# A change to a kernel

A Trainium2 kernel in raw Bass. Each change is traced through the code before it is run; then its result is given, and at the end why.

## The inputs

From the reference program:

~~~python
D_MODEL = 1024
BATCH = 1
SEQ = 512
DEPTH = 1
DEC_BATCH = 8
DEC_SEQ = 8
PAST_LEN = 1024
PAGE_SIZE = 128
HEAD_DIM = 64
N_HEADS = D_MODEL // (2 * HEAD_DIM)
N_KV_HEADS = N_HEADS // 2
KV_GROUP = N_HEADS // N_KV_HEADS
ATTN_WIDTH = N_HEADS * HEAD_DIM
KV_WIDTH = N_KV_HEADS * HEAD_DIM
N_IDX_HEADS = 8
IDX_DIM = 64
TOPK_MAX = 256
Q_BLOCK = 128
ROPE_THETA = 10000.0
POOL_WINDOWS = (2, 4, 8, 16)
N_POOL_GROUPS = len(POOL_WINDOWS)
POOL_WIDTH = D_MODEL // 2
POOL_GROUP = POOL_WIDTH // N_POOL_GROUPS
POOL_HIST = max(POOL_WINDOWS) - 1
N_GROUPS = 4
EXPERTS_PER_GROUP = 8
N_EXPERTS = N_GROUPS * EXPERTS_PER_GROUP
TOP_K = 2
D_EXPERT = D_MODEL // 2
MOE_BLOCK = 128
RMS_EPS = 1e-6
SEGMENTS = (ATTN_WIDTH, KV_WIDTH, KV_WIDTH, N_IDX_HEADS * IDX_DIM, IDX_DIM, N_IDX_HEADS,
            POOL_WIDTH, D_MODEL, D_MODEL)
PROJ_WIDTH = sum(SEGMENTS)
kernel_name = 'dsa_pool_gated_hmoe_step'
~~~

The reference program's inputs, by name, type and shape:

~~~text
x_prompt: float32 [1, 512, 1024]
x_sample: float32 [8, 8, 1024]
cache_k: float32 [1, 80, 128, 4, 64]
cache_v: float32 [1, 80, 128, 4, 64]
cache_idx_k: float32 [1, 80, 128, 64]
state_pool: float32 [1, 8, 15, 512]
page_table: int32 [8, 8]
attn_norm_g: float32 [1, 1024]
w_in: float32 [1, 1024, 4168]
w_pool: float32 [1, 4, 128, 128]
pool_scale: float32 [1, 512]
w_branch_attn: float32 [1, 512, 1024]
w_branch_pool: float32 [1, 512, 1024]
w_out: float32 [1, 1024, 1024]
ffn_norm_g: float32 [1, 1024]
w_router_group: float32 [1, 1024, 4]
b_router_group: float32 [1, 4]
w_router_expert: float32 [1, 1024, 32]
b_router_expert: float32 [1, 32]
w_exp_gate: float32 [1, 32, 1024, 512]
w_exp_up: float32 [1, 32, 1024, 512]
w_exp_down: float32 [1, 32, 512, 1024]
final_norm_g: float32 [1024]
~~~

## The kernel

This version passes the check below. Parts that the changes do not touch are left out, as marked.

~~~python
import numpy as np
from contextlib import ExitStack
import concourse.bass as bass
from concourse import mybir
F32 = mybir.dt.float32
BF16 = mybir.dt.bfloat16
I32 = mybir.dt.int32
ALU = mybir.AluOpType
ACT = mybir.ActivationFunctionType
AX = mybir.AxisListType.X
P = 128
D = 1024
KD = D // P
SEQ, DB, DS = 512, 8, 8
NS = DB * DS
NT = SEQ + NS
# ... lines 17 to 22 left out
TILES = 5
# ... lines 24 to 30 left out
EG, EPG = 4, 8
NE = EG * EPG
DE = D // 2
KE = DE // P
CAP = 64
MAXB = -(-NT // CAP)
NB = MAXB - 1
FIRST = NE * CAP
SLOTS = NE * CAP * MAXB
ABSENT = 1 << 16
NEG = 1e30
# ... lines 42 to 53 left out
def constants():
# ... lines 55 to 93 left out
    parts["iota"] = np.tile(np.arange(max(NE, CAP)), (P, 1))
# ... lines 95 to 105 left out
    where, at = {}, 0
# ... lines 107 to 110 left out
def program(nc, consts, where, x_prompt, x_sample, cache_k, cache_v, cache_idx_k, state_pool, page_table,
# ... lines 112 to 132 left out
    with ctx:
        AW = 53200
        arena = ctx.enter_context(nc.sbuf_tensor("arena", [P, AW], F32))
# ... lines 136 to 140 left out
        def at(off, *dims, rows=P):
            n = int(np.prod(dims))
            assert off + n <= AW, (off, dims)
            v = arena[0:rows, off:off + n]
            if len(dims) == 2:
                return v.rearrange("p (a b) -> p a b", b=dims[1])
            if len(dims) == 3:
                return v.rearrange("p (a b c) -> p a b c", b=dims[1], c=dims[2])
            return v
        def const(name, rows=P):
            o, n = where[name]
            return arena[0:rows, o:o + n]
        def bank(b, n=512, rows=slice(0, P), at0=0):
            return psum[rows, b * 512 + at0:b * 512 + at0 + n]
# ... lines 155 to 174 left out
        ss2, rt2, rstd2 = stats[:, 35:40], stats[:, 40:45], stats[:, 45:50]
# ... lines 176 to 251 left out
        pgw = at(SMALL + P, P, rows=DB)
# ... lines 253 to 256 left out
        o = SMALL
        SG = o
        sgB = [at(o + k * NT, NT) for k in range(KD)]
        assert SG + KD * NT <= GAR
# ... lines 261 to 267 stand in the diff
        assert where["newcausal"][0] >= BANDS + 4 * DE and where["newcausal"][0] + D <= where["tri"][0]
        RT = o
        t32 = [at(o + j * 160, TILES, NE) for j in range(6)]; o += 960
        gmax, least, top1, top2, vdf, vex, gw, s1, s2, w1, w2, w_lo, w_hi, r1, r2, w_early, w_late = (at(o + j * TILES, TILES) for j in range(17)); o += 17 * TILES
        ghot, gsh, gex = (at(o + j * TILES * EG, TILES, EG) for j in range(3)); o += 3 * TILES * EG
        ab = at(o, 80).bitcast(BF16).rearrange("p (t e) -> p t e", e=NE); o += 80
        dest = arena[:, o:o + 2 * TILES].bitcast(I32).rearrange("p (k t) -> p k t", t=TILES); o += 2 * TILES
# ... lines 275 to 280 stand in the diff
        rbias = at(o, EG + NE); o += EG + NE
        lg = at(o, TILES, EG + NE); o += TILES * (EG + NE)
        signed = at(o, TILES, NE); o += TILES * NE
        assert o <= SG + 128 + 5 * D + 512
        W1 = SMALL - 12288
        assert W1 - D >= XNT + 4096 and SG + 128 + 5 * D <= GAR
        wg2 = at(XNT, KD, DE)
        o = SG + 128
        xs2 = [at(o, D), at(W1 - D, D)]
        xn2 = [at(o + D + s * D, D) for s in range(2)]
        xn2T = [at(o + 3 * D + s * D, KD, P) for s in range(2)]
# ... lines 292 to 296 left out
        xT = [at(o + s * 512, KD // 2, P) for s in range(2)]; o += 1024
# ... lines 298 to 303 left out
        sidx2 = arena[:, o:o + 2].bitcast(I32); o += 2
        sidx = [sidx2[:, s:s + 1] for s in range(2)]
        syid = [arena[:, o + s:o + s + 1].bitcast(I32) for s in range(2)]; o += 2
        rowx, rowy = at(o, NE), at(o + NE, NE); o += 2 * NE
# ... lines 308 to 320 left out
        y_d = nc.dram_tensor("y_d", (SLOTS, D), F32, kind="Internal").ap()
        y_halves = y_d.rearrange("r (h n) -> (r h) n", h=2)
        ident = const("ident")
        tab3 = {n: const(n).rearrange("p (t c) -> p t c", c=HALF) for n in ("cos", "nsin", "sin")}
        band = {n: const(n).rearrange("p (g c) -> p g c", g=NG)
                for n in ("bandcur", "bandprev", "bandfirst", "bandnew", "bandhist")}
        dmask = const("dmask").rearrange("p (b c) -> p b c", c=NS)
        expand_f = const("expand", NS)
        S = {n: sem(n) for n in ("""
            const_in tab_in const2_in page_in pg_wide gain_in gain_t wqi_in hist_in wpool_in vnew_in late_in st_ready
            gi_ready sq_done rt_done dg_ready xt_done xn_ready
            jp je ki_roped rope_done tp te qs_zero wr_zero
            wi_done wl_ready is_done rl_ready acc_done ss_done ss_relu sw_done acc_ev
# ... lines 334 to 340 stand in the diff
        s_y = [sem(f"y_rows_in{i}") for i in range(TILES)]
        s_res = sem("resid_in")
        s_ring = [sem(f"ring_in{s}") for s in range(2)]
        s_rs = [sem(f"roped_stored{s}") for s in range(2)]
# ... lines 345 to 347 left out
        s_xst = [sem(f"xn2_stored{s}") for s in range(2)]
        M = [{n: sem(f"{n}{s}") for n in
              ("xg_in xt_done xt_ev gu_done silu h_ready "
# ... lines 351 to 354 left out
        OV, N0 = M[0], NE // 2
# ... lines 356 to 375 left out
        stored = {s: 0 for s in range(2)}
# ... lines 377 to 381 left out
        def stores_done(eng):
# ... lines 383 to 385 left out
            for s in range(2):
                eng.wait_ge(s_rs[s], stored[s])
        block = ctx.enter_context(nc.Block())
        @block.sync
        def _(sp):
# ... lines 391 to 417 left out
            sp.dma_start(y_d[0:FIRST, :].rearrange("(p r) (h n) -> p (r h) n", p=P, h=2),
                         zrow.unsqueeze(1).to_broadcast([P, 2 * FIRST // P, 512])).then_inc(S["fill_out"], 16)
# ... lines 420 to 423 left out
            for s in range(2):
                sp.wait_ge(s_rs[s], stored[s])
# ... lines 426 to 431 left out
            sp.wait_ge(S["att_all"], 1)
            stores_done(sp)
            load_ring(8)
            sp.wait_ge(S["gs_done"], len(gb_raw))
# ... lines 436 to 442 stand in the diff
                sp.dma_start(wr[:, :, 0:EG], w_router_group[0].rearrange("(k p) n -> p k n", p=P)).then_inc(S["late_in"], 16)
                sp.dma_start(wr[:, :, EG:EG + NE], w_router_expert[0].rearrange("(k p) n -> p k n", p=P)).then_inc(S["late_in"], 16)
            g_v = w_exp_gate[0].rearrange("e (p k) n -> e p (k n)", k=KD)
            u_v = w_exp_up[0].rearrange("e (p k) n -> e p (k n)", k=KD)
# ... lines 447 to 460 left out
            def load_down(e, j):
                sp.dma_start(by_half(wd[j]), d_v[bass.ds(e, 1), :, :].squeeze(0)).then_inc(s_wd[j], 16)
            def load_six(i, skip=0):
                for c in range(skip, 6):
# ... lines 465 to 468 left out
                    load_down(6 * i + c, c % 3)
            load_gate_up(0, 0)
            load_down(0, 0)
# ... lines 472 to 475 left out
            sp.wait_ge(S["h_done"], TILES)
            sp.dma_start(flat(wu[1]), u_v[1]).then_inc(s_gu[1], 16)
            load_down(1, 1)
            sp.wait_ge(s_xst[0], 48)
# ... lines 480 to 487 stand in the diff
                if half:
                    sp.wait_ge(M[0]["gu_done"], 1)
                else:
                    sp.wait_ge(S["first_half"], 1)
# ... lines 492 to 494 left out
            sp.wait_ge(M[0]["y_done"], 1)
            load_down(3, 0)
# ... lines 497 to 512 left out
            over = sp.value_load(flag[0:1, 0:1], min_val=0, max_val=NT)
            with sp.If(over > CAP):
                sp.wait_ge(S["y_comb"], TILES)
                with sp.Fori(0, NE) as e:
                    sp.wait_ge(OV["y_done"], e * NB + N0)
# ... lines 518 to 528 left out
        def _(pe):
# ... lines 530 to 608 left out
            def index_prompt(j):
                i = QI_ORDER[j]
                L = P * (i + 1)
                for k in range(NI // 2):
# ... lines 613 to 617 left out
                    for a in range(2):
                        rows = slice(64 * a, 64 * a + 64)
# ... lines 620 to 659 left out
            for bp in range(DB // 2):
# ... lines 661 to 663 left out
                for b2 in range(2):
                    for par in range(2):
                        rows = slice(64 * par, 64 * par + 64)
# ... lines 667 to 735 left out
            t0 = tn[0]
            for n in range(1, PRE):
                gate_part(n, 0, KD)
            for u in range(U + 2):
                if u < U:
# ... lines 741 to 745 left out
                    for a in range(2):
                        rows = slice(64 * a, 64 * a + 64)
# ... lines 748 to 775 left out
            for bp in range(DB // 2):
# ... lines 777 to 814 left out
                for r in range(RP):
                    for b2 in range(2):
                        rows = slice(64 * b2, 64 * b2 + 64)
                        pe.matmul(bank(7, 256, rows), probsT[:, r, rows], vb[:, b2, r * 256:(r + 1) * 256],
                                  start=(r == 0), stop=False)
                for b2 in range(2):
                    rows = slice(64 * b2, 64 * b2 + 64)
# ... lines 822 to 844 left out
            for p3 in range(3):
# ... lines 846 to 848 left out
                for m in range((EARLY - 24) // 2 if p3 == 0 else 0, 4):
                    for hh in range(2):
                        tc = slice(HN * hh, HN * hh + HN)
                        if p3 == 0:
# ... lines 853 to 855 left out
                            last.then_inc(S["g_done"], 1)
                            g_evac("gate_ev")
                        else:
                            for br, src in enumerate((attnT, poT)):
# ... lines 860 to 862 left out
                                last.then_inc(S["g_done"], 1)
                                g_evac("br_ev")
            ring_ready(R_OUT)
            pe.wait_ge(S["m_done"], KD * 2)
            pe.wait_ge(S["late_in"], 80)
            def out_proj(i, half):
                if i >= 2 and half == 0:
                    pe.wait_ge(S["h_add"], i - 1)
# ... lines 871 to 879 left out
                if half:
                    last.then_inc(S["h_done"], 1)
            def turn_2(i):
                r = rows_of(i)
                pe.wait_ge(S["h_add"], i + 1)
                for half in range(2):
                    g = 2 * i + half
                    if g >= 2:
                        pe.wait_ge(S["x2e"], g - 1)
# ... lines 889 to 891 left out
                    last.then_inc(S["x2t"], 1)
            def route(i):
                r = rows_of(i)
                pe.wait_ge(S["x2e"], 2 * i + 2)
                if i >= 2:
                    pe.wait_ge(S["r_add"], i - 1)
                for k in range(KD):
                    last = pe.matmul(bank(2 + i % 2, P, slice(0, r)), xn2T[i % 2][:, k, 0:r], wr[:, k, :], start=(k == 0), stop=(k == KD - 1))
                last.then_inc(S["r_done"], 1)
# ... lines 901 to 912 left out
            route(TILES - 2)
            turn_2(TILES - 1)
            route(TILES - 1)
            pe.wait_ge(S["tri_ready"], 1)
# ... lines 917 to 923 stand in the diff
                for j in range(min(i, TILES - 1) + 1):
                    lhs = trib if j == i else oneb
                    last = pe.matmul(bank(4, NE, at0=i * NE), lhs, ab[:, j, :], start=(i == TILES and j == 0), stop=(j == min(i, TILES - 1)))
            last.then_inc(S["rank_done"], 1)
            keep_busy(7, 2, resid[:, 0, 0:512])
            pe.wait_ge(S["oh_ready"], 1)
            for i in range(TILES):
                for k in range(2):
                    for half in range(2):
                        last = pe.matmul(bank(5, NE, slice(CAP * half, CAP * half + CAP)), onehot[:, i, k, :], t32[5 * k][:, i, :],
                                         start=(i == 0 and k == 0), stop=(i == TILES - 1 and k == 1))
            last.then_inc(S["tok_done"], 1)
            def turn_x(m, s, n):
# ... lines 937 to 940 left out
                last.then_inc(m["xt_done"], 1)
            def gate_up(m, s, n, j=0, halves=None, first=False):
                pe.wait_ge(m["xt_ev"], n + 1)
                for k in range(KD):
# ... lines 945 to 947 left out
                    for q in range(2):
                        rows, cut = slice(CAP * q, CAP * q + CAP), slice(256 * q, 256 * q + 256)
# ... lines 950 to 972 left out
            def expert(i, c, last=False, first=False):
                s, j = c % 2, c % 3
                m, n, use = M[s], 3 * i + c // 2, 2 * i + c // 3 + 1
                if last:
                    pe.wait_ge(S["part_in"], 64 + 32 * s)
                    gate_up(m, s, n, j, GU_STEP[j] * use)
                else:
                    if first and c == 3:
                        pe.wait_ge(S["part_in"], 32)
                    pe.wait_ge(s_gu[j], GU_STEP[j] * use)
                    gate_up(m, s, n, j, first=first and c == 0)
                if not (last and s):
                    turn_x(M[1 - s], 1 - s, n + s)
                turn_h(m, s, n)
                pe.wait_ge(s_wd[j], 16 * use)
                down(m, s, n, j)
# ... lines 989 to 999 left out
            over = pe.value_load(flag[0:1, 0:1], min_val=0, max_val=NT)
# ... lines 1001 to 1014 left out
        def _(act):
# ... lines 1016 to 1131 left out
            for i in range(TILES):
# ... lines 1133 to 1135 left out
                if split_rows(i, 512):
                    act.copy(unat[0:r, i, 0:256], bank(b, 256, slice(0, r)))
                    act.copy(unat[0:r, i, 256:512], bank(b, 256, slice(r, 2 * r))).then_inc(S["je"], 1)
                else:
                    act.copy(unat[0:r, i, :], bank(b, 512, slice(0, r))).then_inc(S["je"], 1)
                if i == 0:
                    k_turned(PT_TILES)
            for i in range(TILES):
                r = rows_of(i)
                act.wait_ge(S["dt_done"], i + 1)
                act.copy(dT[:, :, i * P:i * P + r], bank(4 + i % 2).rearrange("p (g t) -> p g t", t=P)[:, :, 0:r]).then_inc(S["dt_ev"], 1)
            for g in range(NG):
                act.wait_ge(S["po_done"], g + 1)
                act.activation(poT[:, g, 0:SEQ], bank(6 + g % 2), ACT.Copy, scale=pscale[:, g:g + 1])
                act.activation(poT[:, g, SEQ:NT], bank(4 + g % 2, NS), ACT.Copy, scale=pscale[:, g:g + 1]).then_inc(S["po_ev"], 1)
            for n in range(PRE):
                act.wait_ge(S["g_done"], n + 1)
                act.copy(sgA[n // 2][:, HN * (n % 2):HN * (n % 2) + HN], bank(2 + n % 2, HN)).then_inc(S["raw_ev"], 1)
            units = [(i, k) for i in range(PT_TILES) for k in range(NH // 2)]
            U = len(units)
            for u in range(U + 2):
# ... lines 1157 to 1170 left out
                if u >= 2:
                    i, k = units[u - 2]
                    act.wait_ge(S["pv_done"], u - 1)
                    act.copy(attnT[:, k, i * P:(i + 1) * P], bank(6 + (u - 2) % 2, P)).then_inc(S["ot_ev"], 1)
            act.wait_ge(S["pv_done"], U)
            for bp in range(DB // 2):
# ... lines 1177 to 1183 left out
                act.activation(probs, psum[:, 4 * 512:4 * 512 + LS], ACT.Exp, bias=snmax, scale=SCALE, accum_out=ssum).then_inc(S["sex_done"], 1)
# ... lines 1185 to 1193 left out
                act.activation(onat, bank(7, 256), ACT.Copy, scale=srec).then_inc(S["son_done"], 1)
            stores_done(act)
            act.wait_ge(S["raw_ev"], EARLY)
            act.wait_ge(S["son_done"], DB // 2)
            for k in range(len(gb_raw)):
                act.activation(sgB[k], gb_raw[k], ACT.Sigmoid).then_inc(S["gs_done"], 1)
            for k in range(KD):
                act.activation(sgA[k], sgA[k], ACT.Sigmoid).then_inc(S["gs_done"], 1)
            for n in range(EARLY, 32):
                act.wait_ge(S["g_done"], n + 1)
                act.activation(sgB[(n - 16) // 2][:, HN * (n % 2):HN * (n % 2) + HN], bank(4 + (n - EARLY) % 4, HN), ACT.Sigmoid).then_inc(S["gate_ev"], 1)
# ... lines 1205 to 1240 stand in the diff
            act.wait_ge(S["flag_ready"], 1)
            over = act.value_load(flag[0:1, 0:1], min_val=0, max_val=NT)
            with act.If(over > CAP):
# ... lines 1244 to 1250 stand in the diff
                act.nop()
            act.activation(warm, eps, ACT.Sqrt)
            for i in range(TILES):
                r = rows_of(i)
# ... lines 1255 to 1258 left out
                act.activation(psum[0:r, b:b + D], resid[0:r, i, :], ACT.Square, accum_out=ss3[0:r, i:i + 1]).then_inc(S["sq3"], 1)
                act.wait_ge(S["sq3"], i + 1)
                act.activation(rt3[0:r, i:i + 1], ss3[0:r, i:i + 1], ACT.Sqrt, bias=eps[0:r], scale=1.0 / D).then_inc(S["rt3"], 1)
        @block.vector
        def _(dve):
            chain = [0]
            def link(ins):
                chain[0] += 1
                ins.then_inc(S["dvc"], 1)
                dve.wait_ge(S["dvc"], chain[0])
# ... lines 1269 to 1274 left out
            dve.tensor_copy(pgw.rearrange("b (j g) -> b j g", g=GR), pgi.unsqueeze(2).to_broadcast([DB, NPAGE, GR])).then_inc(S["pg_wide"], 1)
            dve.wait_ge(S["gain_t"], 2)
            dve.tensor_scalar(gidx, bank(3, DB), float(GR), const("lane"), ALU.mult, ALU.add).then_inc(S["gi_ready"], 1)
            def scaled_ident(i):
                dve.wait_ge(S["rt_done"], i + 1)
                link(dve.reciprocal(rstd1[:, i:i + 1], rt1[:, i:i + 1]))
                if i >= 2:
                    dve.wait_ge(S["xt_done"], 2 * (i - 1))
# ... lines 1283 to 1285 left out
            for g in range(2 * TILES):
                i, half = g // 2, g % 2
                r = rows_of(i)
                dve.wait_ge(S["xt_done"], g + 1)
                dve.tensor_tensor(xnT[:, 4 * half:4 * half + 4, i * P:i * P + r], bank(g % 2).rearrange("p (k t) -> p k t", t=P)[:, :, 0:r],
                                  gain1[:, 4 * half:4 * half + 4].unsqueeze(2).to_broadcast([P, 4, r]), ALU.mult).then_inc(S["xn_ready"], 1)
# ... lines 1292 to 1308 left out
            dve.tensor_tensor(wl, dmask, bank(6, NS).unsqueeze(1).to_broadcast([P, DB // 2, NS]), ALU.mult).then_inc(S["wl_ready"], 1)
# ... lines 1310 to 1372 left out
                dve.tensor_copy(dst[:, cols_h], bank(2 + n % 2 if n < SAMPLE_G else 2, HN)).then_inc(S["raw_ev"], 1)
# ... lines 1374 to 1419 left out
            for mg in range(2):
                dve.wait_ge(S["gs_done"], KD + len(gb_raw))
                if mg:
                    dve.wait_ge(S["gate_ev"], 32 - EARLY)
                for m in range(4):
                    for hh in range(2):
                        a, b = (t[4 * mg + m][:, HN * hh:HN * hh + HN] for t in (sgA, sgB))
                        for v in (a, b):
                            dve.wait_ge(S["g_done"], 32 + n + 1)
                            dve.tensor_tensor(v, bank(4 + (32 - EARLY + n) % 4, HN), v, ALU.mult).then_inc(S["br_ev"], 1)
                            n += 1
                        dve.wait_ge(S["br_ev"], n)
                        dve.tensor_tensor(a, a, b, ALU.add).then_inc(S["m_done"], 1)
            stores_done(dve)
            dve.memset(lg, 0.0)
            def add_residual(i):
                r = rows_of(i)
                dve.wait_ge(S["h_done"], i + 1)
                b = (4 + 2 * (i % 2)) * 512
                if i == PT_TILES:
                    dve.tensor_tensor(resid[0:r, i, 0:512], bank(4, 512, slice(0, r)), resid[0:r, i, 0:512], ALU.add)
                    dve.tensor_tensor(resid[0:r, i, 512:D], bank(4, 512, slice(r, 2 * r)), resid[0:r, i, 512:D], ALU.add).then_inc(S["h_add"], 1)
                else:
                    dve.tensor_tensor(resid[0:r, i, :], psum[0:r, b:b + D], resid[0:r, i, :], ALU.add).then_inc(S["h_add"], 1)
            def take_turned(i):
                r = rows_of(i)
                for half in range(2):
                    g = 2 * i + half
                    dve.wait_ge(S["x2t"], g + 1)
                    if i >= 2:
                        dve.wait_ge(S["r_done"], i - 1)
                    dve.tensor_tensor(xn2T[i % 2][:, 4 * half:4 * half + 4, 0:r], bank(g % 2).rearrange("p (k t) -> p k t", t=P)[:, :, 0:r],
                                      gain2[:, 4 * half:4 * half + 4].unsqueeze(2).to_broadcast([P, 4, r]), ALU.mult).then_inc(S["x2e"], 1)
                dve.wait_ge(S["rt2"], i + 1)
                dve.reciprocal(rstd2[0:r, i:i + 1], rt2[0:r, i:i + 1]).then_inc(S["rs2"], 1)
            def take_logits(i):
                r = rows_of(i)
                dve.wait_ge(S["rs2"], i + 1)
                dve.wait_ge(S["r_done"], i + 1)
                dve.scalar_tensor_tensor(lg[0:r, i, :], bank(2 + i % 2, EG + NE, slice(0, r)), rstd2[0:r, i:i + 1], rbias[0:r, :],
                                         ALU.mult, ALU.add).then_inc(S["r_add"], 1)
            dve.tensor_tensor(signed, const("valid").unsqueeze(2).to_broadcast([P, TILES, NE]),
                              const("sign").unsqueeze(1).to_broadcast([P, TILES, NE]), ALU.mult)
            dve.tensor_copy(lastb, const("last"))
            dve.tensor_copy(trib, const("tri"))
            dve.memset(oneb, 1.0).then_inc(S["tri_ready"], 1)
# ... lines 1466 to 1475 stand in the diff
                add_residual(i)
            take_logits(TILES - 2)
# ... lines 1478 to 1508 stand in the diff
            link(dve.tensor_tensor(t32[2], rank, t32[4], ALU.mult))
            dve.tensor_reduce(r1, t32[1], AX, ALU.add)
            link(dve.tensor_reduce(r2, t32[2], AX, ALU.add))
            for k, r in enumerate((r1, r2)):
                ins = dve.tensor_tensor(onehot[:, :, k, :], iota[:, 0:CAP].unsqueeze(1).to_broadcast([P, TILES, CAP]),
                                        r.unsqueeze(2).to_broadcast([P, TILES, CAP]), ALU.is_equal)
            ins.then_inc(S["oh_ready"], 1)
            dve.wait_ge(S["oh_ready"], 1)
            for hot, r, sl in ((t32[3], r1, s1), (t32[4], r2, s2)):
                dve.tensor_tensor(t32[1], hot, const("base").unsqueeze(1).to_broadcast(over_e), ALU.mult)
                link(dve.tensor_tensor(t32[2], hot, const("jump").unsqueeze(1).to_broadcast(over_e), ALU.mult))
# ... lines 1520 to 1542 stand in the diff
            link(dve.tensor_tensor(gw, gw, gmax, ALU.mult))
            link(dve.reciprocal(w1, gw))
            link(dve.tensor_tensor(w2, w1, vex, ALU.mult))
            link(dve.tensor_tensor(top1, s1, s2, ALU.is_lt))
            link(dve.tensor_scalar(top2, top1, -1.0, 1.0, ALU.mult, ALU.add))
            for w, first, second in ((w_lo, top1, top2), (w_hi, top2, top1)):
                link(dve.tensor_tensor(gw, w1, first, ALU.mult))
                link(dve.tensor_tensor(gmax, w2, second, ALU.mult))
                link(dve.tensor_tensor(w, gw, gmax, ALU.add))
            link(dve.tensor_tensor(gw, s1, s2, ALU.min))
            link(dve.scalar_tensor_tensor(w_early, gw, FIRST - CAP - 0.5, w_lo, ALU.is_lt, ALU.mult))
            link(dve.tensor_tensor(w_late, w_lo, w_early, ALU.subtract))
# ... lines 1555 to 1562 stand in the diff
                dve.tensor_copy(yo[s], bank(4 + s)).then_inc(m["y_ev"], 1)
            def add_rows(i, k, w):
                r = rows_of(i)
                return dve.scalar_tensor_tensor(resid[0:r, i, :], yg[i][k][0:r, :], w[0:r, i:i + 1], resid[0:r, i, :], ALU.mult, ALU.add)
            for s in range(2):
                expert(M[s], s, 0)
            with dve.Fori(1, NE // 2 - 1) as i:
                for s in range(2):
                    expert(M[s], s, i, 16 * i)
            expert(M[0], 0, NE // 2 - 1, 16 * (NE // 2 - 1))
            expert_h(M[1], 1, NE // 2 - 1)
            for i in range(TILES):
                dve.wait_ge(s_y[i], 16)
                add_rows(i, 0, w_early).then_inc(S["y_comb"], 1)
            dve.wait_ge(S["y_comb"], TILES)
            dve.wait_ge(S["flag_ready"], 1)
# ... lines 1579 to 1585 stand in the diff
                link(last)
            with dve.Else():
                dve.nop()
            def final(i):
                r = rows_of(i)
                if i == 0:
                    dve.wait_ge(S["late_in"], 96)
# ... lines 1593 to 1595 left out
                dve.scalar_tensor_tensor(yout[i][0:r, :], resid[0:r, i, :], rstd3[0:r, i:i + 1], fgrow[0:r, :], ALU.mult, ALU.mult).then_inc(S["fin_ready"], 1)
# ... lines 1597 to 1603 left out
        def _(pool):
            chain = [0]
            def link(ins):
                chain[0] += 1
                ins.then_inc(S["plc"], 1)
                pool.wait_ge(S["plc"], chain[0])
# ... lines 1610 to 1710 left out
                last.then_inc(S["knew_ev"], 1)
            pool.wait_ge(S["att_all"], 1)
            stores_done(pool)
            pool.memset(wr, 0.0).then_inc(S["wr_zero"], 1)
# ... lines 1715 to 1726 stand in the diff
            pool.wait_ge(s_xst[1], 32)
            pool.wait_ge(S["fill_out"], 32)
            pool.memset(xg[0], 0.0)
            link(pool.memset(xg[1], 0.0))
            pool.wait_ge(S["tok_out"], 1)
            for e in range(2):
                gather_x(e, M[e]["xg_in"])
            pool.wait_ge(S["tok_out"], 2)
            with pool.Fori(1, NE // 2) as i:
                for s in range(2):
                    pool.wait_ge(M[s]["xt_done"], i)
                    pool.tensor_copy(sidx[s], rowx[:, bass.ds(2 * i + s, 1)]).then_inc(S["sidx_set"], 1)
# ... lines 1739 to 1741 left out
                    pool.wait_ge(M[s]["y_ev"], i)
                    pool.sem_inc(S["passed"], 1)
                    pool.tensor_copy(syid[s], rowy[:, bass.ds(2 * i + s - 2, 1)]).then_inc(S["sidx_set"], 1)
# ... lines 1745 to 1747 left out
            def rows_last(s):
                pool.wait_ge(M[s]["y_st"], 16 * (NE // 2 - 1))
                pool.tensor_copy(syid[s], rowy[:, NE - 2 + s:NE - 1 + s]).then_inc(S["sidx_set"], 1)
                pool.wait_ge(S["sidx_set"], 2 * NE - 3 + s)
            def store_last(s):
                pool.wait_ge(M[s]["y_ev"], NE // 2)
# ... lines 1754 to 1758 left out
            pool.wait_ge(M[0]["y_st"], 16 * (NE // 2))
            pool.wait_ge(M[1]["y_st"], 16 * (NE // 2 - 1))
            for i in range(TILES):
                r = rows_of(i)
                pool.indirect_dma_start(yg[i][0][0:r, :], None, y_d[0:FIRST - CAP, :], bass.IndirectOffsetOnAxis(ap=dest[0:r, 0, i:i + 1], axis=0),
                                        bounds_check=FIRST - CAP - 1, oob_is_err=False).then_inc(s_y[i], 16)
            store_last(1)
            pool.wait_ge(S["flag_ready"], 1)
            over = pool.value_load(flag[0:1, 0:1], min_val=0, max_val=NT)
# ... lines 1768 to 1773 left out
            with pool.If(over > CAP):
                for s in range(2):
                    pool.wait_ge(M[s]["y_st"], 16 * (NE // 2))
                    pool.wait_ge(M[s]["y_done"], NE // 2)
# ... lines 1778 to 1791 left out
                with pool.Fori(0, NE) as e:
                    with pool.Fori(0, NB) as b:
                        n = e * NB + b
                        pool.wait_ge(OV["xt_done"], n + N0)
                        for half in range(2):
                            pool.dma_start(oslot[CAP * half:CAP * half + CAP, :], tab_d[bass.ds(n * CAP + FIRST, CAP), :]).then_inc(S["sidx_in"], 16)
                        pool.wait_ge(S["sidx_in"], 32 * n + 32)
                        pool.sem_inc(S["passed"], 1)
                        pool.tensor_scalar(orow, oslot, float(ABSENT), 2.0, ALU.min, ALU.mult).then_inc(S["sidx_set"], 1)
                        pool.wait_ge(S["sidx_set"], 2 * NE - 1 + 2 * n)
                        pool.sem_inc(S["passed"], 1)
                        pool.tensor_scalar(sidx[0], orow, const("half"), None, ALU.add).then_inc(S["sidx_set"], 1)
# ... lines 1804 to 1806 left out
                        pool.wait_ge(OV["y_ev"], n + N0 + 1)
                        pool.sem_inc(S["passed"], 1)
                        rows = y_d[bass.ds(n * CAP + FIRST, CAP), :]
                        for half in range(2):
                            pool.dma_start(rows[:, 512 * half:512 * half + 512], yo[0][64 * half:64 * half + 64, :]).then_inc(OV["y_st"], 16)
                pool.wait_ge(OV["y_st"], 32 * (N0 + NE * NB) - 16 * N0)
# ... lines 1813 to 1815 left out
            with pool.Else():
                pool.wait_ge(M[1]["y_st"], 16 * (NE // 2))
# ... lines 1818 to 1823 left out
def kernel(**inputs):
# ... lines 1825 to 1831 left out
    ins = [nc.dram_tensor(n, a.shape, mybir.dt.from_np(a.dtype), kind="ExternalInput").ap() for n, a in arrays.items()]
# ... lines 1833 to 1836 left out
~~~

## The check

Each version is built for the chip and then run in the instruction-level simulator with its race detector on. The run must end, and the outputs must be finite and agree with the reference within bounds. A version can fail by a data race, a semaphore race, a deadlock, NaN or inf, wrong values, a read of memory that it has not written, or a refusal by the build. The simulator fills memory that was never written with NaN and refuses most reads of bytes that still belong to an earlier tile. The race detector takes semaphore waits and drains, with what follows from them, as order. Queue order serves between TensorE's matmuls and transposes, except in the row-tile case below; on another engine it does not order a compute instruction's write after an earlier compute instruction's read, whatever the distance. It also counts as data races, when nothing orders them, two engines on one PSUM bank and 32-partition quadrant, reads included; two matmuls from different row tiles of one tiling mode into one bank and quadrant; and two Pool instructions in which different Q7 cores both read or both write the same 16 partitions, the cores being counted from each operand's start partition. A wait on an engine's compute instruction covers its earlier compute instructions. Most reads of SBUF or PSUM bytes last written under another tensor's name are refused, padding included.

## Change 1, to the kernel above

~~~diff
--- before.py
+++ after.py
@@ -261,7 +261,7 @@
         o = GAR + 4 * NT
         W0 = max(o, SG + 7000); o = W0 + 12288
         W2D = o
-        g2row, wr = at(W2D + D, D), at(W2D + 2 * D, KD, P); o += 4 * D
+        wr = at(W2D + 2 * D, KD, P); o += 4 * D
         assert W2D + 2 * D >= ZB and KD * P == D
         resid = at(o, TILES, D); o += TILES * D
         fgrow = at(where["newcausal"][0], D)
@@ -275,6 +275,7 @@
         toki = arena[:, o:o + TILES].bitcast(I32); o += TILES
         lastb = at(o, NE // 2).bitcast(BF16); o += NE // 2
         pmax = at(o, TILES); o += TILES
+        g2cols = at(o, KD); o += KD
         flag = arena[:, o:o + 1].bitcast(I32); o += 1
         assert o <= AW - 512, o
         o = SG + 128 + 5 * D
@@ -334,7 +335,7 @@
             ki_out v_out u_out fill_out dt_done dt_ev po_done po_ev
             lg_done ml_done mx_done ex_done pn_done pv_done ot_ev mask_s ebf_ready
             sl_done smx_done sex_done srec_done spv_done son_done sot_done sot_ev knew_ev att_all
-            g_done raw_ev gs_done gate_ev br_ev m_done h_done h_add sq2 rt2 rs2 xs2_r x2t x2e xn2_r r_done r_add
+            g_done raw_ev gs_done gate_ev br_ev m_done h_done h_add sq2 rt2 rs2 x2t x2e xn2_r r_done r_add
             gexp_in gexp_out tri_ready a_ready rank_done flag_ready zero_st zero_w dest_ready sc_st
             y_comb sq3 rt3 rs3 fin_ready y_out part_in sidx_set oh_ready tok_done tok_out sidx_in dvc plc passed first_half""").split()}
         s_x = [sem(f"x_in{i}") for i in range(TILES)]
@@ -436,7 +437,7 @@
             for i in range(TILES):
                 sp.dma_start(resid[0:rows_of(i), i, :], x_rows[i]).then_inc(s_res, 16)
             with nc.allow_non_contiguous_dma(reason="router weights and rows for all partitions"):
-                sp.dma_start(g2row, ffn_norm_g.to_broadcast([P, D])).then_inc(S["late_in"], 16)
+                sp.dma_start(g2cols, ffn_norm_g[0].rearrange("(p k) -> p k", k=KD)).then_inc(S["late_in"], 16)
                 sp.dma_start(rbias[:, 0:EG], b_router_group.to_broadcast([P, EG])).then_inc(S["late_in"], 16)
                 sp.dma_start(rbias[:, EG:], b_router_expert.to_broadcast([P, NE])).then_inc(S["late_in"], 16)
                 sp.wait_ge(S["wr_zero"], 1)
@@ -480,8 +481,9 @@
             sp.wait_ge(s_xst[1], 32)
             sp.dma_start(flat(wu2[0]), u_v[2, :, 0:4 * DE]).then_inc(s_gu[2], 16)
             sp.dma_start(flat(wu2[1]), u_v[2, :, 4 * DE:]).then_inc(s_gu[2], 16)
+            sp.wait_ge(S["r_done"], TILES)
+            load_down(2, 2)
             sp.wait_ge(M[1]["xg_in"], 16)
-            load_down(2, 2)
             sp.wait_ge(S["late_in"], 80)
             sp.dma_start(fgrow, final_norm_g.unsqueeze(0).to_broadcast([P, D])).then_inc(S["late_in"], 16)
             for half in range(2):
@@ -917,7 +919,7 @@
             pe.wait_ge(S["h_add"], TILES)
             pe.matmul(bank(4, NE), oneb, lastb, start=True, stop=False)
             keep_busy(7, 7, resid[:, 0, 0:512])
-            pe.wait_ge(S["a_ready"], 1)
+            pe.wait_ge(S["a_ready"], 2)
             for i in range(TILES + 1):
                 if 0 < i < TILES:
                     pe.matmul(bank(4, NE, at0=i * NE), oneb, lastb, start=True, stop=False)
@@ -1205,36 +1207,31 @@
             for i in range(TILES):
                 r = rows_of(i)
                 act.wait_ge(S["h_add"], i + 1)
-                if i >= 2:
-                    act.wait_ge(S["xn2_r"], i - 1)
                 act.activation(xs2[i % 2][0:r, :], resid[0:r, i, :], ACT.Square, accum_out=ss2[0:r, i:i + 1]).then_inc(S["sq2"], 1)
                 act.wait_ge(S["sq2"], i + 1)
                 act.activation(rt2[0:r, i:i + 1], ss2[0:r, i:i + 1], ACT.Sqrt, bias=eps[0:r], scale=1.0 / D).then_inc(S["rt2"], 1)
                 act.wait_ge(S["rs2"], i + 1)
-                act.activation(xs2[i % 2][0:r, :], resid[0:r, i, :], ACT.Copy, scale=rstd2[0:r, i:i + 1]).then_inc(S["xs2_r"], 1)
+                if i >= 2:
+                    act.wait_ge(s_xst[i % 2], 16 * (i // 2))
+                act.activation(xn2[i % 2][0:r, :].rearrange("r (h p t) -> r p h t", h=2, t=4), resid[0:r, i, :].rearrange("r (p h t) -> r p h t", h=2, t=4),
+                               ACT.Copy, scale=rstd2[0:r, i:i + 1]).then_inc(S["xn2_r"], 1)
             for n, (src, dst) in enumerate(((gsh, gex), (vdf, vex))):
                 act.wait_ge(S["gexp_in"], n + 1)
                 act.activation(dst, src, ACT.Exp).then_inc(S["gexp_out"], 1)
-            def take_x(m, s, n):
-                act.wait_ge(m["xt_done"], n + 1)
-                act.copy(xT[s].rearrange("p k t -> p (k t)"), bank(0)).then_inc(m["xt_ev"], 1)
             def silu(m, s, n):
                 act.wait_ge(m["gu_done"], n + 1)
                 act.activation(sg[s], bank(2 + s, DE // 2), ACT.Silu).then_inc(m["silu"], 1)
             def take_h(m, s, n):
                 act.wait_ge(m["ht_done"], n + 1)
                 act.copy(hT[s].rearrange("p k t -> p (k t)"), bank(1, KE * CAP)).then_inc(m["ht_ev"], 1)
-            def expert_pair(i, last_pair=False):
+            def expert_pair(i):
                 for s in range(2):
                     silu(M[s], s, i)
-                    if not (last_pair and s == 1):
-                        take_x(M[1 - s], 1 - s, i + s)
                     take_h(M[s], s, i)
-            take_x(M[0], 0, 0)
             expert_pair(0)
             with act.Fori(1, NE // 2 - 1) as i:
                 expert_pair(i)
-            expert_pair(NE // 2 - 1, True)
+            expert_pair(NE // 2 - 1)
             act.wait_ge(M[1]["y_done"], NE // 2)
             act.wait_ge(M[1]["y_st"], 16 * (NE // 2 - 1))
             act.copy(yo[1], bank(5)).then_inc(M[1]["y_ev"], 1)
@@ -1244,7 +1241,6 @@
                 with act.Fori(0, NE) as e:
                     with act.Fori(0, NB) as b:
                         n = e * NB + b + N0
-                        take_x(OV, 0, n)
                         silu(OV, 0, n)
                         take_h(OV, 0, n)
             with act.Else():
@@ -1466,10 +1462,48 @@
             dve.tensor_copy(toki, const("tok")).then_inc(S["tri_ready"], 1)
             dve.wait_ge(s_res, 16 * TILES)
             dve.wait_ge(S["late_in"], 80)
+            iota = const("iota")
+            def first_of(v, n, top, hot, a, b, low):
+                shape = [P, v.shape[1], n]
+                def over(x):
+                    return x.unsqueeze(2).to_broadcast(shape)
+                link(dve.tensor_reduce(top, v, AX, ALU.max))
+                link(dve.tensor_tensor(a, v, over(top), ALU.is_equal))
+                link(dve.scalar_tensor_tensor(b, a, -64.0, iota[:, 0:n].unsqueeze(1).to_broadcast(shape), ALU.mult, ALU.add))
+                link(dve.tensor_reduce(low, b, AX, ALU.min))
+                link(dve.tensor_tensor(hot, b, over(low), ALU.is_equal))
+            def choose(t0, t1):
+                ts, n = slice(t0, t1), t1 - t0
+                over_e = [P, n, NE]
+                gl, el = lg[:, ts, 0:EG], lg[:, ts, EG:]
+                gm, gh, low, best, second = gmax[:, ts], ghot[:, ts, :], least[:, ts], top1[:, ts], top2[:, ts]
+                a, b, v, hot1, hot2, row2 = (t[:, ts, :] for t in t32)
+                first_of(gl, EG, gm, gh, a[:, :, 0:EG], b[:, :, 0:EG], low)
+                ins = dve.tensor_tensor(gsh[:, ts, :], gl, gm.unsqueeze(2).to_broadcast([P, n, EG]), ALU.subtract)
+                if t1 == TILES:
+                    ins.then_inc(S["gexp_in"], 1)
+                link(dve.tensor_scalar(gh, gh, NEG, -NEG, ALU.mult, ALU.add))
+                link(dve.tensor_tensor(v.rearrange("p t (g e) -> p t g e", e=EPG), el.rearrange("p t (g e) -> p t g e", e=EPG),
+                                       gh.unsqueeze(3).to_broadcast([P, n, EG, EPG]), ALU.add))
+                first_of(v, NE, best, hot1, a, b, low)
+                link(dve.scalar_tensor_tensor(v, hot1, -2 * NEG, v, ALU.mult, ALU.add))
+                first_of(v, NE, second, hot2, a, b, low)
+                ins = dve.tensor_tensor(vdf[:, ts], second, best, ALU.subtract)
+                if t1 == TILES:
+                    ins.then_inc(S["gexp_in"], 1)
+                link(dve.tensor_tensor(a, hot1, hot2, ALU.add))
+                dve.tensor_tensor(ab[:, ts, :], a, signed[:, ts, :], ALU.mult).then_inc(S["a_ready"], 1)
+                dve.wait_ge(S["a_ready"], 2 if t1 == TILES else 1)
+                rows = const("rowx")[:, ts].unsqueeze(2).to_broadcast(over_e)
+                dve.tensor_tensor(a, hot1, rows, ALU.mult)
+                dve.tensor_tensor(row2, hot2, rows, ALU.mult)
+            FIRST_TILES = 2
             add_residual(0)
             add_residual(1)
             for i in range(2, TILES):
                 take_turned(i - 2)
+                if i == TILES - 1:
+                    choose(0, FIRST_TILES)
                 take_logits(i - 2)
                 if i == TILES - 1:
                     take_turned(i - 1)
@@ -1478,31 +1512,8 @@
             take_turned(TILES - 1)
             take_logits(TILES - 1)
             dve.wait_ge(S["r_add"], TILES)
-            iota = const("iota")
-            def first_of(v, n, top, hot, a, b):
-                def over(x):
-                    return x.unsqueeze(2).to_broadcast([P, TILES, n])
-                link(dve.tensor_reduce(top, v, AX, ALU.max))
-                link(dve.tensor_tensor(a, v, over(top), ALU.is_equal))
-                link(dve.scalar_tensor_tensor(b, a, -64.0, iota[:, 0:n].unsqueeze(1).to_broadcast([P, TILES, n]), ALU.mult, ALU.add))
-                link(dve.tensor_reduce(least, b, AX, ALU.min))
-                link(dve.tensor_tensor(hot, b, over(least), ALU.is_equal))
-            gl, el = lg[:, :, 0:EG], lg[:, :, EG:]
-            first_of(gl, EG, gmax, ghot, t32[0][:, :, 0:EG], t32[1][:, :, 0:EG])
-            dve.tensor_tensor(gsh, gl, gmax.unsqueeze(2).to_broadcast([P, TILES, EG]), ALU.subtract).then_inc(S["gexp_in"], 1)
-            link(dve.tensor_scalar(ghot, ghot, NEG, -NEG, ALU.mult, ALU.add))
-            link(dve.tensor_tensor(t32[2].rearrange("p t (g e) -> p t g e", e=EPG), el.rearrange("p t (g e) -> p t g e", e=EPG),
-                                   ghot.unsqueeze(3).to_broadcast([P, TILES, EG, EPG]), ALU.add))
-            first_of(t32[2], NE, top1, t32[3], t32[0], t32[1])
-            link(dve.scalar_tensor_tensor(t32[2], t32[3], -2 * NEG, t32[2], ALU.mult, ALU.add))
-            first_of(t32[2], NE, top2, t32[4], t32[0], t32[1])
-            dve.tensor_tensor(vdf, top2, top1, ALU.subtract).then_inc(S["gexp_in"], 1)
-            link(dve.tensor_tensor(t32[0], t32[3], t32[4], ALU.add))
-            dve.tensor_tensor(ab, t32[0], signed, ALU.mult).then_inc(S["a_ready"], 1)
+            choose(FIRST_TILES, TILES)
             over_e = [P, TILES, NE]
-            dve.wait_ge(S["a_ready"], 1)
-            dve.tensor_tensor(t32[0], t32[3], const("rowx").unsqueeze(2).to_broadcast(over_e), ALU.mult)
-            dve.tensor_tensor(t32[5], t32[4], const("rowx").unsqueeze(2).to_broadcast(over_e), ALU.mult)
             dve.wait_ge(S["rank_done"], 1)
             rank = bank(4, TILES * NE).rearrange("p (t e) -> p t e", e=NE)
             dve.tensor_tensor(t32[1], rank, t32[3], ALU.mult)
@@ -1520,23 +1531,29 @@
                 dve.tensor_reduce(sl, t32[1], AX, ALU.add)
                 link(dve.tensor_reduce(gmax, t32[2], AX, ALU.add))
                 dve.tensor_tensor(sl, sl, r, ALU.add)
+                if hot is t32[3]:
+                    dve.wait_ge(S["tok_done"], 1)
+                    dve.tensor_scalar(sidx2, bank(5, 2), const("lift"), None, ALU.add).then_inc(S["tok_out"], 1)
+                    dve.tensor_scalar(rowx, bank(5, NE), const("lift"), None, ALU.add)
+                    link(dve.tensor_scalar(rowy, bank(5, NE), 0.0, float(ABSENT), ALU.is_ge, ALU.mult))
+                    dve.tensor_tensor(rowy, rowy, const("rowy"), ALU.add).then_inc(S["tok_out"], 1)
                 link(dve.tensor_scalar(pmax, r, -1.0, CAP - 1.0, ALU.mult, ALU.add))
                 link(dve.tensor_tensor(pmax, pmax, r, ALU.max))
                 link(dve.tensor_tensor(gmax, gmax, pmax, ALU.add))
                 link(dve.tensor_tensor(gmax, gmax, r, ALU.subtract))
                 link(dve.scalar_tensor_tensor(gmax, pmax, CAP - 0.5, gmax, ALU.is_gt, ALU.mult))
                 link(dve.tensor_tensor(sl, sl, gmax, ALU.add))
-                if hot is t32[3]:
-                    dve.wait_ge(S["tok_done"], 1)
-                    dve.tensor_scalar(sidx2, bank(5, 2), const("lift"), None, ALU.add).then_inc(S["tok_out"], 1)
-                    dve.tensor_scalar(rowx, bank(5, NE), const("lift"), None, ALU.add)
-                    link(dve.tensor_scalar(rowy, bank(5, NE), 0.0, float(ABSENT), ALU.is_ge, ALU.mult))
-                    dve.tensor_tensor(rowy, rowy, const("rowy"), ALU.add).then_inc(S["tok_out"], 1)
             dve.tensor_tensor(dest[:, 0, :], s1, s2, ALU.min)
             dve.tensor_tensor(dest[:, 1, :], s1, s2, ALU.max).then_inc(S["dest_ready"], 1)
             link(dve.tensor_tensor(t32[1][:, 0, :], bank(4, NE, at0=TILES * NE), const("sign"), ALU.mult))
             link(dve.tensor_reduce(least[:, 0:1], t32[1][:, 0, :], AX, ALU.max))
             dve.tensor_copy(flag, least[:, 0:1]).then_inc(S["flag_ready"], 1)
+            def take_x(m, s, n):
+                dve.wait_ge(m["xt_done"], n + 1)
+                dve.tensor_tensor(xT[s].rearrange("p t (h c) -> p t h c", h=2), bank(0).rearrange("p (t h c) -> p t h c", h=2, c=CAP),
+                                  g2cols.rearrange("p (h t) -> p t h", t=KD // 2).unsqueeze(3).to_broadcast([P, KD // 2, 2, CAP]),
+                                  ALU.mult).then_inc(m["xt_ev"], 1)
+            take_x(M[0], 0, 0)
             dve.wait_ge(S["gexp_out"], 2)
             link(dve.tensor_reduce(gw, gex, AX, ALU.add))
             link(dve.tensor_scalar(gmax, vex, 1.0, None, ALU.add))
@@ -1555,8 +1572,10 @@
             def expert_h(m, s, n):
                 dve.wait_ge(m["silu"], n + 1)
                 dve.tensor_tensor(hb[s], sg[s], bank(2 + s, DE // 2, at0=DE // 2), ALU.mult).then_inc(m["h_ready"], 1)
-            def expert(m, s, n, stored=None):
+            def expert(m, s, n, stored=None, ahead=True):
                 expert_h(m, s, n)
+                if ahead:
+                    take_x(M[1 - s], 1 - s, n + s)
                 dve.wait_ge(m["y_done"], n + 1)
                 if stored is not None:
                     dve.wait_ge(m["y_st"], stored)
@@ -1579,7 +1598,8 @@
             over = dve.value_load(flag[0:1, 0:1], min_val=0, max_val=NT)
             with dve.If(over > CAP):
                 with dve.Fori(N0, N0 + NE * NB) as n:
-                    expert(OV, 0, n, 32 * n - 16 * N0)
+                    take_x(OV, 0, n)
+                    expert(OV, 0, n, 32 * n - 16 * N0, ahead=False)
                 dve.wait_ge(S["sc_st"], 16 * 3 * TILES)
                 for i in range(TILES):
                     last = add_rows(i, 0, w_late)
@@ -1715,12 +1735,6 @@
             pool.wait_ge(S["late_in"], 80)
             for i in range(TILES):
                 r = rows_of(i)
-                pool.wait_ge(S["xs2_r"], i + 1)
-                if i >= 2:
-                    pool.wait_ge(s_xst[i % 2], 16 * (i // 2))
-                pool.tensor_tensor(xn2[i % 2][0:r, :].rearrange("r (h p t) -> r p h t", h=2, t=4),
-                                   xs2[i % 2][0:r, :].rearrange("r (p h t) -> r p h t", h=2, t=4),
-                                   g2row[0:r, :].rearrange("r (p h t) -> r p h t", h=2, t=4), ALU.mult).then_inc(S["xn2_r"], 1)
                 pool.wait_ge(S["xn2_r"], i + 1)
                 pool.dma_start(xn2_d[2 * i * P:2 * (i * P + r), :].rearrange("(n h) d -> n (h d)", h=2), xn2[i % 2][0:r, :]).then_inc(s_xst[i % 2], 16)
             pool.wait_ge(s_xst[0], 48)
~~~

### Trace

1. The diff, hunk by hunk.
 - Layout: `g2row` is gone, `wr` stays at W2D+2D, and `g2cols` (8 columns) comes before `flag`, so `flag` moves by 8.
 - `xs2_r` is removed.
 - SP: the `g2row` load becomes a `g2cols` load. `load_down(2, 2)` now follows `r_done >= 5` and precedes the `xg_in` wait.
 - PE waits `a_ready >= 2`.
 - ACT writes `xn2` itself, permuted and without gain. `take_x` leaves ACT.
 - DVE: expert choice is split into `choose(0, 2)` and `choose(2, 5)`. The `tok_out` block moves earlier. `take_x` arrives with a `g2cols` multiply.
 - Pool loses its multiply.

2. `late_in` count. `g2cols`, two `rbias` loads and two `wr` loads make 5 × 16 = 80. `fgrow` is issued after SP waits for 80 and brings 96. The totals agree with `dve.wait_ge(S["late_in"], 80)`, which precedes every `take_x`, so `g2cols` is written before it is read.

3. Space. From `t32` to `flag` the block is 960+85+60+80+10+5+16+5+8+1 = 1230 columns, against `assert o <= AW - 512`. The start of RT rests on unprinted SMALL and GAR, so no total can be formed. Growth is 32 bytes per partition.

4. Is the gain applied to the right elements? ACT writes position h·512+p·4+t from d = p·8+h·4+t. `g2cols[p, k]` holds gain d = 8p+k with k = 4h+t. `take_x` views bank 0 as (t h c) and `g2cols` as `p t h` broadcast over c = 64, giving [128,4,2,64] on all three operands. The weights are also `(p k)`. The router path keeps `gain2` in `take_turned`. Values agree. One PSUM input and one SBUF input is legal for VectorE; the pattern is a partition dim plus three, as in the removed Pool multiply.

5. Is ACT's `xn2` write ordered? For i = 0 it follows `h_add >= 1`, hence DVE's reads of `sgB`, whose columns lie under it (SG+1152 onward; `sgB` ends at SG+4608). i = 2 waits `s_xst[0] >= 16`, i = 3 `s_xst[1] >= 16`, i = 4 `s_xst[0] >= 32`, matching one 16 per store. `rs2 >= i+1` covers the scale. The `Square` scratch of i+2 comes after the `sq2` wait of i. Pool waits `xn2_r >= i+1` before storing. No cycle: Pool needs only `xn2_r`, ACT only an older store.

6. Does moving `take_x` deadlock? PE runs gate_up(s), turn_x(1-s), turn_h(s), down(s). DVE runs expert_h(s), take_x(1-s), then waits `y_done`. expert_h needs `silu`, which needs `gu_done`; take_x needs `xt_done`, which comes before turn_h. Pool's gather of M1 for pair i needs `y_ev` of slot 0 at i, from pair i-1. Counts: M0 gets 1 + 15 (s = 1, n = 0..14) = 16, M1 gets n = 0..15 = 16. In overflow, n starts at 16, and `take_x` stands before `expert(..., ahead=False)`. The chain closes.

7. `xT` overwrite: PE issues turn_x after its last gate_up on that slot, and a wait on PE's matmul covers earlier ones. `xt_done` therefore orders the DVE write after PE's reads.

8. `load_down(2, 2)`: `r_done >= 5` covers all of `route`'s reads of `wr`, and nothing reads `g2row` now. Whether `zrow` (the `fill_out` source, formerly covered through Pool's `fill_out` wait) lies under `wd[2]` depends on left-out lines and stays undecided.

9. `tok_out` move: it follows `tok_done >= 1`, and `rowy` is linked before its second write. The final inc covers `rowx`. The `sl` sum before it is covered by the next link. No new conflict.

10. Inside `choose`: `ab` reads `a`, and the later overwrite of `a` waits `a_ready` 1, then 2. PE waits 2. The tile slices 0:2 and 2:5 are disjoint. `gexp_in` is raised only by the second call, once after both halves of `gsh` and once after both halves of `vdf` have been written. Links cover `low`, `a` and `b` reuse.

11. What orders the first read of `lg` in `choose(0, 2)`? DVE order around it:
 - i=2: take_turned(0), take_logits(0), add_residual(2).
 - i=3: take_turned(1), take_logits(1) (`r_add` 2), add_residual(3) (`h_add` 4).
 - i=4: take_turned(2), then `choose(0, FIRST_TILES)`.
 
 Its first instruction is `link(dve.tensor_reduce(top, v, AX, ALU.max))` on `lg[:, 0:2, 0:4]`. The `link` wait comes after that instruction. Tile 1 of `lg` was written by take_logits(1) on the same engine. The former code put `dve.wait_ge(S["r_add"], TILES)` before its reduce; that wait now stands only before `choose(2, 5)`.

12. Could a wait inside take_turned(2) cover it?
 - `x2t >= 5, 6`: turn_2(2) waits `h_add >= 3`, `x2e >= 3` and `>= 4`. These are add_residual(2) and take_turned(1), both issued before take_logits(1).
 - `r_done >= 1`: route(0).
 - `rt2 >= 3`: ACT at i = 2 waits `h_add >= 3`, and before it `rs2 >= 2`, which take_turned(1) raises.
 - PE's out_proj(4) waits only `h_add >= 3`; route(2) waits `r_add >= 1`.
 
 What would serve is `r_add >= 2`, `h_add >= 4`, `x2e >= 5` or `rs2 >= 3` behind one of these waits, and on the printed lines none of them stands there. PE's driving loop (901 to 912) is left out, but the waits inside its helpers are printed.

13. Does queue order help? Four DVE instructions lie between the write and the read. On the chip, the Trainium skill (VectorE) reports that the per-op DRAIN does not make a same-engine read-after-write safe, and also that one intervening op removed the stale read in the measurement. The detector, however, takes waits and drains as order, and among compute instructions gives queue order only between TensorE's matmuls and transposes, the row-tile case apart. The read of `lg` tile 1 is therefore unordered with its write. Values would probably still be right, so the detector is what would report it.

14. Weighing. Layout, gain algebra, semaphore counts and the expert pipeline close. The remaining fault is the missing `r_add` wait before `choose(0, 2)`, met on every schedule if the detector holds DVE read-after-write to waits. The `zrow` doubt is only possible. The forecast is a data race on `lg`, tempered by the distance between the two instructions and by the unprinted PE loop.

Verdict before the run: it fails with a data race (chance of passing: 40 in 100).

### Result

The version failed with a data race.

~~~text
RaceCondition: Single-core race (core 0)
READ(arena) without proper synchronization with prior op WRITE(arena) which is DVE instruction #501, but this READ is only synchronized with DVE instructions through #500.
Prior Instruction I-4629 : DVE TensorScalarPtr wait:S[r_done]>=2 out=[dt.float32@arena_set+26952:[[53200, 128], [1, 36]]] in=[dt.float32@psum_set+1536:[[4096, 128], [1, 36]], dt.float32@arena_set+4142:[[53200, 128], [1, 1]], dt.float32@arena_set+26880:[[53200, 128], [1, 36]]] op0=AluOpType.mult reverse0=False op1=AluOpType.add reverse1=False apply_transpose=False is_tensor_scalar_addr=False is_scalar_tensor_tensor=True is_tensor_tensor_scan=False negate_second_output=False  update:S[r_add]++1
Current Instruction I-4640 : DVE TensorReduce out=[dt.float32@arena_set+52368:[[53200, 128], [1, 2]]] in=[dt.float32@arena_set+26916:[[53200, 128], [36, 2], [1, 4]]] op=AluOpType.max axis=AxisListType.X  update:S[dvc]++1
~~~

## Trying a fix

Step 11 found it. The WRITE, I-4629 (DVE #501, `r_done>=2`), puts tile 1 of `lg` at 26952 = 26916 + 36. The READ, I-4640, spans tiles 0 and 1 from 26916 and is ordered only through #500. `choose(0, FIRST_TILES)` needs `r_add >= 2` beforehand.

~~~diff
--- before.py
+++ after.py
@@ -1504,4 +1504,5 @@
                 take_turned(i - 2)
                 if i == TILES - 1:
+                    dve.wait_ge(S["r_add"], FIRST_TILES)
                     choose(0, FIRST_TILES)
                 take_logits(i - 2)
~~~

`take_logits(0)` and `take_logits(1)` each raise `r_add` once and are issued before the new wait, so the count of 2 is reached without help from later work and no deadlock arises. The second call keeps its wait for `TILES`. No space or count changes. What remains is a fault that the early stop hid: `zrow` perhaps under `wd[2]`, or early reuse of the routing scratch, both resting on left-out lines. A pass is more likely than not. Chance of passing: 77 in 100.

The patched version passed the check.

The run confirms that the wait removes the race and that no second fault follows in the simulator; the patched version was not run on a chip. The patch cures the fault and gives up none of the change: the early `choose(0, FIRST_TILES)` stays, and `DVE` waits only for its own earlier instructions. The forecast's two doubts, about `zrow` and about early reuse of the routing scratch, rested on left-out lines, and the run reports no fault in either. The other hunks were not tested one by one.

## Why change 1 failed

The deciding rule comes from the check: on `DVE`, order between a write and a later read must come from a wait or a drain, or from what follows from them; between compute instructions of one engine, queue order serves only between TensorE's matmuls and transposes, except in the row-tile case. Before the change, `dve.wait_ge(S["r_add"], TILES)` stood ahead of every read in the expert choice. The `link` in `first_of` cannot replace it, since it waits after its own instruction.

On a chip, harm is unlikely: the VectorE page of the Trainium skill says that DRAIN does not make a read-after-write safe, yet one intervening `DVE` op removed the stale read as measured, and four stand here.

The trace in hindsight. Steps 11 and 12 decided it, and they hold: the waits inside `take_turned(2)` reach back only to `take_turned(1)`, whose last instruction, the reciprocal, is #500. Step 13's four intervening instructions recount correctly: one in `add_residual(3)`, three in `take_turned(2)`.

Step 8's `zrow` doubt rested on left-out lines; the patched version keeps the same `load_down(2, 2)` lines and passes, so the simulator reports nothing there. Step 12 left PE's driving loop unseen, and the message confirms that it supplied no order.

To carry over. When a batched DVE computation is split so that part of it runs earlier, find the wait that guarded its first read and check that the early part is still ordered after the writes of the tiles it reads, by a wait, a drain or what follows from them; a `link` helper that waits after its instruction does not guard that instruction's own inputs.
